# A change to a kernel

A Trainium2 kernel in Tile for eight cores. Each change is traced through the code before it is run; then its result is given, and at the end why.

## The inputs

From the reference program:

~~~python
D_MODEL = 1024
BATCH = 1
SEQ = 512
DEPTH = 1
PLE_DIM = 256
HEAD_DIM = 64
MOBA_HEADS = 8
MOBA_BLOCK = 256
MOBA_TOPK = 3
MOBA_Q_CHUNK = 32
NSA_HEADS = 8
NSA_KV_GROUPS = 2
NSA_HPG = NSA_HEADS // NSA_KV_GROUPS
NSA_CMP_LEN = 32
NSA_CMP_STRIDE = 16
NSA_CMP_HIDDEN = 2 * HEAD_DIM
NSA_SEL_BLOCK = 64
NSA_SEL_TOPN = 16
NSA_WINDOW = 512
NSA_Q_CHUNK = 64
WIN_Q_BLOCK = 128
REL_BUCKETS = 32
REL_MAX_DIST = 128
N_ATTN_HEADS = MOBA_HEADS + NSA_HEADS
MOBA_WIDTH = MOBA_HEADS * HEAD_DIM
NSA_WIDTH = NSA_HEADS * HEAD_DIM
NSA_KV_WIDTH = NSA_KV_GROUPS * HEAD_DIM
NSA_GATE_COLS = 3 * NSA_HEADS
MERGE_COLS = 2 * D_MODEL
IN_SIZES = (MOBA_WIDTH, MOBA_WIDTH, MOBA_WIDTH, NSA_WIDTH) + (NSA_KV_WIDTH,) * 6 + (NSA_GATE_COLS, MERGE_COLS)
IN_COLS = 3 * MOBA_WIDTH + NSA_WIDTH + 6 * NSA_KV_WIDTH + NSA_GATE_COLS + MERGE_COLS
D_FF = 128 * (-(-8 * D_MODEL // (3 * 128)))
CONV_W = 3
RMS_EPS = 1e-6
SCALE = HEAD_DIM ** -0.5
kernel_name = 'hybrid_moba_nsa_convffn_ple'
~~~

The reference program's inputs, by name, type and shape, before any split over the cores:

~~~text
x: bfloat16 [1, 512, 1024]
p: bfloat16 [1, 1, 512, 256]
rel_bias: bfloat16 [16, 32]
attn_norm: bfloat16 [1, 1024]
w_in: bfloat16 [1, 1024, 4888]
moba_q_gain: bfloat16 [1, 64]
moba_k_gain: bfloat16 [1, 64]
nsa_q_gain: bfloat16 [1, 64]
nsa_k_gain: bfloat16 [1, 3, 64]
cmp_pos_k: bfloat16 [1, 32, 64]
cmp_w1_k: bfloat16 [1, 2048, 128]
cmp_w2_k: bfloat16 [1, 128, 64]
cmp_pos_v: bfloat16 [1, 32, 64]
cmp_w1_v: bfloat16 [1, 2048, 128]
cmp_w2_v: bfloat16 [1, 128, 64]
w_br_moba: bfloat16 [1, 512, 1024]
w_br_nsa: bfloat16 [1, 512, 1024]
w_o: bfloat16 [1, 1024, 1024]
ffn_norm: bfloat16 [1, 1024]
w_up: bfloat16 [1, 1024, 5632]
conv_w: bfloat16 [1, 3, 5632]
conv_b: bfloat16 [1, 5632]
w_down: bfloat16 [1, 2816, 1024]
w_ple_gate: bfloat16 [1, 1024, 1024]
w_ple: bfloat16 [1, 256, 1024]
~~~

## The kernel

This version passes the check below. Parts that the changes do not touch are left out, as marked.

~~~python
import math
import ml_dtypes
import numpy as np
import concourse.bass as bass
from concourse import mybir
RG = [list(range(8))]
BF = mybir.dt.bfloat16
F16 = mybir.dt.float16
F32 = mybir.dt.float32
AF = mybir.ActivationFunctionType
ALU = mybir.AluOpType
AX = mybir.AxisListType
# ... lines 13 to 25 left out
def _onehot():
    d = np.arange(113)
    b = _bucket(d)
    oh = np.zeros((32, 113), np.float32)
    oh[b, d] -= 1.0
    oh[31, :] += 1.0
    return np.concatenate([oh[:, ::-1], oh], 1)
def kernel(tc, ins, outs):
    nc = tc.nc
    mm = nc.tensor.matmul
    tr = nc.tensor.transpose
    act = nc.scalar.activation
    ET = mybir.EngineType
    ident_np = np.eye(128, dtype=np.float32)
    blk = np.zeros((128, 128), np.float32)
    blk[:64, :64] = 1.0
    blk[64:, 64:] = 1.0
    c16 = nc.inline_tensor(np.concatenate([ident_np, blk, ident_np[::-1]], 1).astype(np.float16), name="c16")
    oh_d = nc.inline_tensor(_onehot().astype(ml_dtypes.bfloat16), name="oh_d")
    i24 = nc.inline_tensor(np.eye(24, dtype=np.float32).astype(np.float16), name="i24")
    NB = 1376
    with (
        tc.sbuf_pool(name="const", bufs=1) as C,
        tc.sbuf_pool(name="work", bufs=2) as W,
        tc.sbuf_pool(name="att", bufs=3) as A,
        tc.psum_pool(name="ps", bufs=1) as PS,
        tc.tile_pool(name="dram", bufs=1, space=bass.MemoryType.DRAM) as D,
        nc.allow_low_precision(reason="fp16/bf16 operands with fp32 accumulation"),
# ... lines 54 to 60 stand in the diff
        k16 = C.tile([128, 384], F16, name="k16")
        nc.scalar.dma_start(out=k16[:], in_=c16[:, :])
        id16 = k16[:, 0:128]
        blk16 = k16[:, 128:256]
        flip = k16[:, 256:384]
        rbT = C.tile([32, 2, 8], BF, name="rbT")
        nc.scalar.dma_start(out=rbT[:], in_=ins["rel_bias"].rearrange("(a h) b -> b a h", a=2))
        nc.scalar.preload_act_table_set("natural_log_exp_and_others")
        x_in = ins["x"][0].rearrange("(t p) d -> p t d", p=128)
        xt = C.tile([128, 4, 1024], BF, name="xt", tag="s1")
        for t in range(4):
            load(out=xt[:, t], in_=x_in[:, t])
        rows = C.tile([8, 128], BF, name="rows")
        nc.gpsimd.dma_start(out=rows[:], in_=ins["attn_norm"][0].rearrange("(k p) -> k p", p=128))
        oh = C.tile([32, 226], BF, name="oh")
        nc.gpsimd.dma_start(out=oh[:], in_=oh_d[:, :])
        rows2 = C.tile([20, 128], BF, name="rows2")
        nc.vector.memset(rows2[:], 0.0)
        nc.gpsimd.dma_start(out=rows2[0:1, 0:64], in_=ins["moba_q_gain"][:, :])
        nc.gpsimd.dma_start(out=rows2[0:1, 64:128], in_=ins["nsa_q_gain"][:, :])
        nc.gpsimd.dma_start(out=rows2[2:3, 0:64], in_=ins["moba_k_gain"][:, :])
        nc.gpsimd.dma_start(out=rows2[1:4, 64:128], in_=ins["nsa_k_gain"][0])
        nc.gpsimd.dma_start(out=rows2[4:12, :], in_=ins["ffn_norm"][0].rearrange("(k p) -> k p", p=128))
# ... lines 84 to 91 stand in the diff
        nc.vector.memset(bsb[:, 1008:NB], 0.0)
        pid = nc.sync.partition_id()
        gid = pid // 4
        qid = pid % 4
        ppid = nc.gpsimd.partition_id()
        apid = nc.scalar.partition_id()
        vq8 = (vpid % 4) * 8
        aq8 = (apid % 4) * 8
        vg4 = (vpid // 4) * 4
        win = ins["w_in"][0]
        winp = win.rearrange("(k p) n -> p k n", p=128)
        wm = C.tile([128, 8, 664], BF, name="wm", tag="s4")
        w1 = C.tile([128, 2, 4, 128], BF, name="w1")
        nc.gpsimd.dma_start(out=wm[:, :, 448:472], in_=winp[:, :, 2816:2840])
        for s_, nm in enumerate(("cmp_pos_k", "cmp_pos_v")):
            nc.gpsimd.dma_start(
                out=rows2[12 + 4 * s_ : 16 + 4 * s_, :],
                in_=ins[nm][0].rearrange("(i a) d -> i (a d)", a=2)[bass.ds((ppid % 4) * 4, 4), :],
            )
        sel = C.tile([24, 3], F16, name="sel")
        nc.gpsimd.dma_start(
            out=sel[:],
            in_=i24[:, :].rearrange("r (j h) -> r j h", j=3)[:, :, bass.ds(ppid, 1)].rearrange("r j o -> r (j o)"),
        )
        w2 = C.tile([128, 2, 64], BF, name="w2")
        nc.gpsimd.dma_start(out=w2[:, 0], in_=ins["cmp_w2_k"][0])
        nc.gpsimd.dma_start(out=w2[:, 1], in_=ins["cmp_w2_v"][0])
        def load_wm(items):
            for dst, off, own in items:
                load(
                    out=wm[:, :, dst : dst + 64],
                    in_=winp[:, :, off : off + 512][:, :, bass.ds((pid if own else gid) * 64, 64)],
                )
        load_wm([(0, 0, 1), (64, 1536, 1), (128, 512, 1), (192, 2304, 0)])
        bdr = D.tile([2, NB], BF, name="bdr")
        rv = C.tile([128, 2, 256], BF, name="rv", tag="m1")
        cbT = C.tile([31, 512], BF, name="cbT")
        strip = C.tile([128, 2, 512], BF, name="strip")
        nc.gpsimd.memset(strip[:, :, 0:256], 0.0)
        vext = C.tile([128, 3, 4, 65], F16, name="vext")
        nc.gpsimd.memset(vext[:, :, :, 64:65], 1.0)
        vce = C.tile([31, 65], F16, name="vce")
        nc.gpsimd.memset(vce[:, 64:65], 1.0)
        wmg = C.tile([128, 8, 256], BF, name="wmg")
        wbr = C.tile([128, 2, 4, 1024], BF, name="wbr")
        wo = C.tile([128, 8, 1024], BF, name="wo")
        wup = C.tile([128, 8, 2, 352], BF, name="wup")
        wdn = C.tile([128, 3, 1024], BF, name="wdn")
        wpl = C.tile([128, 2, 1024], BF, name="wpl")
        wpg = C.tile([128, 8, 1024], BF, name="wpg")
        KD = [128, 128, 96]
        def load_br():
            nc.vector.memset(wbr[0:1, 0, 0, 0:1], 0.0)
            for k in range(0, 4, 2):
                for a, nm in enumerate(("w_br_moba", "w_br_nsa")):
                    load(out=wbr[:, a, k : k + 2], in_=ins[nm][0].rearrange("(k p) n -> p k n", p=128)[:, k : k + 2])
# ... lines 148 to 154 stand in the diff
                    load(out=wup[:, k : k + 4, a, :], in_=up_src[:, k : k + 4, a, bass.ds(pid * 352, 352)])
# ... lines 156 to 163 stand in the diff
        po = C.tile([64, 256], BF, name="po")
        cwr = C.tile([4, 2, 352], BF, name="cwr")
        hT = C.tile([128, 8, 512], F16, name="hT", tag="s2")
        gcol = C.tile([128, 28], F32, name="gcol")
        pos16 = C.tile([128, 8], F16, name="pos16")
        gq = C.tile([128, 1], F32, name="gq")
        xs_, tp_ = {}, {}
        def xstat(t):
            junk = W.tile([128, 1024], BF, name="junk", tag="f1")
            ss = W.tile([128, 1], F32, name="ss")
            act(junk[:], xt[:, t], AF.Square, accum_out=ss[:])
            ln = W.tile([128, 1], F32, name="ln")
            act(ln[:], ss[:], AF.Ln, bias=epst[:], scale=1.0 / 1024)
            rs = W.tile([128, 1], F32, name="rs")
            act(rs[:], ln[:], AF.Exp, scale=-0.5)
            xs_[t] = rs
        def xscale(t):
            xs = W.tile([128, 1024], F16, name="xs")
            nc.vector.tensor_scalar(out=xs[:], in0=xt[:, t], scalar1=xs_[t][:], scalar2=None, op0=ALU.mult)
            xs_[t] = xs
        def xtr(t):
            tp = bank("a", [128, 8, 128], F16)
# ... lines 186 to 218 stand in the diff
                   rhs=hT[:, k, hf * 256 : hf * 256 + 256], start=(k == 0), stop=(k == 7))
        def proj(ps, c0, m):
            for k in range(8):
                mm(ps[0:m], lhsT=wm[:, k, c0 : c0 + m], rhs=hT[:, k, :], start=(k == 0), stop=(k == 7))
        def norm1(ps, lo):
# ... lines 224 to 232 stand in the diff
            return rsv
        def norm3(ps, lo, gain, rsv, name):
            out = C.tile([128, 512], F16, name=name)
            nc.vector.scalar_tensor_tensor(
# ... lines 237 to 258 stand in the diff
        nc.vector.tensor_copy(pos16[:], rps2[:, 12:20])
        nc.vector.tensor_scalar(out=gq[:], in0=gcol[:, 0:1], scalar1=-0.125, scalar2=None, op0=ALU.mult)
# ... lines 261 to 288 stand in the diff
        hsl = C.tile([128, 64], F32, name="hsl")
        hrec = C.tile([128, 8, 64], F32, name="hrec", tag="m2")
        gate = C.tile([128, 3, 4], F32, name="gate")
        yt = C.tile([128, 4, 128], F16, name="yt")
        ynsa = C.tile([128, 4, 64], F32, name="ynsa")
        pcT = C.tile([31, 4, 128], F16, name="pcT")
# ... lines 295 to 311 stand in the diff
                for i in range(4):
                    mm(hps[:, s_, 31:32], lhsT=w1[:, s_, i, :], rhs=pos16[:, s_ * 4 + i : s_ * 4 + i + 1], start=(i == 0), stop=(i == 3))
            nc.vector.tensor_copy(hsl[:], hps[:].rearrange("p a b -> p (a b)"))
            with tc.collective(replica_groups=RG, shared_outs=[hrec[:]], sems=1) as cc:
                (r,) = cc.sems
                inc = cc.remote_dma_broadcast_einops(hrec[:], hsl[:], remote_sem=r, repeat="R p f -> S p R f")
                cc.wait_inc(r, inc, acquire=[hrec[:]])
            load_br()
        def gates2():
            gps = bank("d", [128, 3, 4])
            for t in range(4):
                mm(gps[:, :, t], lhsT=glT[:, t * 128 : (t + 1) * 128], rhs=sel[:], start=True, stop=True)
            st["gps"] = gps
        def gates3():
            ge = C.tile([128, 3, 4], F32, name="ge")
# ... lines 327 to 339 stand in the diff
                (r,) = cc.sems
                inc = cc.remote_dma_broadcast_einops(
                    mgr[:].rearrange("p r a f -> p r (a f)"), mgs[:].rearrange("p r a f -> p r (a f)"),
                    remote_sem=r, rearrange="R p S f -> S p R f",
                )
                cc.wait_inc(r, inc, acquire=[mgr[:]])
        def stage1(u):
# ... lines 347 to 352 stand in the diff
            cm = A.tile([128, 1], F32, name="cm")
            nc.vector.tensor_tensor_reduce(
                out=cs[:, :n], in0=sp[:, :n], in1=strip[:, h, 384 - qt * 128 : 512], scale=1.0, scalar=3e38,
                op0=ALU.add, op1=ALU.min, accum_out=cm[:],
            )
            pe = A.tile([128, 512], F16, name="pe")
            act(pe[:, :n], cs[:, :n], AF.Exp, scale=-1.0, bias=cm[:])
            st[u] = pe
        def stage2(u):
            qt, ai = units[u]
            pt = bank("b", [128, 4, 128], F16)
            for j in range(qt + 1):
                tr(pt[:, j], st[u][:, j * 128 : (j + 1) * 128], id16)
            pts = A.tile([128, 4, 128], F16, name="pts")
            if u % 2:
                nc.vector.tensor_copy(pts[:, : qt + 1], pt[:, : qt + 1])
            else:
                act(pts[:, : qt + 1], pt[:, : qt + 1], AF.Copy)
            st[u] = pts
# ... lines 372 to 378 stand in the diff
            pp_ = po_t[qt]
            den = A.tile([128, 3], F32, name="den")
            nc.vector.reciprocal(den[:], pp_[:, :, 64])
            nc.vector.tensor_tensor(out=den[:, 1:3], in0=den[:, 1:3], in1=gate[:, 1:3, qt], op=ALU.mult)
            act(yt[:, qt, 0:64], pp_[:, 0, 0:64], AF.Copy, scale=den[:, 0:1])
            o1 = A.tile([128, 64], F32, name="o1")
            act(o1[:], pp_[:, 1, 0:64], AF.Copy, scale=den[:, 1:2])
            nc.vector.scalar_tensor_tensor(
                out=ynsa[:, qt], in0=pp_[:, 2, 0:64], scalar=den[:, 2:3], in1=o1[:], op0=ALU.mult, op1=ALU.add
            )
        def cmp1():
            hs = C.tile([128, 64], F32, name="hs")
            nc.vector.tensor_reduce(
                out=hs[:], in_=hrec[:, bass.ds(vg4, 4), :].rearrange("p r f -> p f r"), axis=AX.X, op=ALU.add
            )
            hsv = hs[:].rearrange("p (a b) -> p a b", a=2)
            hx = C.tile([128, 2, 31], F32, name="hx")
            nc.vector.tensor_tensor(out=hx[:], in0=hsv[:, :, 0:31], in1=hsv[:, :, 31:32].to_broadcast([128, 2, 31]), op=ALU.add)
            hz = C.tile([128, 2, 31], F32, name="hz")
            nc.vector.tensor_tensor(out=hz[:], in0=hx[:], in1=hx[:], op=ALU.mult)
            nc.vector.tensor_scalar(out=hz[:], in0=hz[:], scalar1=0.044715, scalar2=1.0, op0=ALU.mult, op1=ALU.add)
            nc.vector.scalar_tensor_tensor(
                out=hz[:], in0=hz[:], scalar=-2.0 * math.sqrt(2.0 / math.pi), in1=hx[:], op0=ALU.mult, op1=ALU.mult
            )
            nc.vector.tensor_scalar(out=hz[:], in0=hz[:], scalar1=80.0, scalar2=None, op0=ALU.min)
            st["hx"], st["hz"] = hx, hz
        def cmp2():
            act(st["hz"][:], st["hz"][:], AF.Exp)
        def cmp3():
            hx, hz = st["hx"], st["hz"]
            nc.vector.tensor_scalar(out=hz[:], in0=hz[:], scalar1=1.0, scalar2=None, op0=ALU.add)
            nc.vector.reciprocal(hz[:], hz[:])
            hid = C.tile([128, 2, 31], F16, name="hid")
            nc.vector.tensor_tensor(out=hid[:], in0=hx[:], in1=hz[:], op=ALU.mult)
            st["hid"] = hid
        def cmp4():
            kps = bank("d", [128, 32])
            mm(kps[64:128, 0:31], lhsT=w2[:, 0], rhs=st["hid"][:, 0], start=True, stop=True)
            vps = bank("d", [31, 64])
            mm(vps[:], lhsT=st["hid"][:, 1], rhs=w2[:, 1], start=True, stop=True)
            csq = C.tile([128, 31], F16, name="csq")
            act(csq[64:128], kps[64:128, 0:31], AF.Square, scale=0.125)
            kcr = C.tile([128, 31], F32, name="kcr")
            nc.vector.tensor_scalar(out=kcr[64:128], in0=kps[64:128, 0:31], scalar1=gcol[64:128, 1:2], scalar2=None, op0=ALU.mult)
            nc.vector.tensor_copy(vce[:, 0:64], vps[:])
            st["csq"], st["kcr"] = csq, kcr
        def cmp5():
            cms = bank("d", [128, 32])
            mm(cms[64:128, 0:31], lhsT=blk16[64:, 64:], rhs=st["csq"][64:128], start=True, stop=True)
            crs = C.tile([128, 31], F32, name="crs")
            act(crs[64:128], cms[64:128, 0:31], AF.Ln, bias=epst[64:128])
            act(crs[64:128], crs[64:128], AF.Exp, scale=-0.5)
            st["crs"] = crs
        def cmp6():
            kcT = C.tile([128, 31], F16, name="kcT")
            nc.vector.tensor_tensor(out=kcT[64:128], in0=st["kcr"][64:128], in1=st["crs"][64:128], op=ALU.mult)
            st["kcT"] = kcT
        def cmp7():
            sc = bank("d", [128, 4, 32])
            for t in range(4):
                mm(sc[:, t, 0:31], lhsT=qT[64:128, t * 128 : (t + 1) * 128], rhs=st["kcT"][64:128, :], start=True, stop=False)
                mm(sc[:, t, 0:31], lhsT=cbT[:, t * 128 : (t + 1) * 128], rhs=flip[0:31, 97:128], start=False, stop=True)
            st["sc"] = sc
        def cmp8():
            sc = st["sc"]
# ... lines 444 to 446 left out
            cce = C.tile([128, 4, 31], F32, name="cce")
            nc.vector.tensor_tensor(out=cce[:], in0=sc[:, :, 0:31], in1=ccm[:].unsqueeze(2).to_broadcast([128, 4, 31]), op=ALU.subtract)
            st["cce"] = cce
        def cmp9():
            pc = C.tile([128, 4, 31], F16, name="pc")
            act(pc[:], st["cce"][:], AF.Exp, scale=-1.0)
            st["pc"] = pc
        def cmp10():
            pcp = bank("d", [31, 4, 128], F16)
            for t in range(4):
                tr(pcp[:, t], st["pc"][:, t], id16)
            nc.vector.tensor_copy(pcT[:], pcp[:])
        def cmp11():
            ocm = bank("d", [128, 4, 65])
            for t in range(4):
                mm(ocm[:, t], lhsT=pcT[:, t], rhs=vce[:], start=True, stop=True)
            denc = C.tile([128, 4], F32, name="denc")
            nc.vector.tensor_scalar(out=denc[:], in0=ocm[:, :, 64], scalar1=0.5, scalar2=None, op0=ALU.max)
            nc.vector.reciprocal(denc[:], denc[:])
            nc.vector.tensor_tensor(out=denc[:], in0=denc[:], in1=gate[:, 0, :], op=ALU.mult)
# ... lines 467 to 485 stand in the diff
        n_u = len(units)
        for i in range(n_u + 3):
            if i < n_u:
                stage1(i)
            if 2 <= i < n_u + 2:
                stage2(i - 2)
            if 3 <= i < n_u + 3:
                stage3(i - 3)
            if i >= 6 and i % 3 == 0:
                stage4(i // 3 - 2)
            for f_ in fill.get(i, ()):
                f_()
        stage4(3)
        nc.vector.tensor_tensor(out=yt[:, :, 64:128], in0=st["oc"][:], in1=ynsa[:], op=ALU.add)
        yT = C.tile([128, 512], F16, name="yT")
        yp = bank("b", [128, 512], F16)
        for t in range(4):
            tr(yp[:, t * 128 : (t + 1) * 128], yt[:, t], id16)
        nc.vector.tensor_copy(yT[:, 0:256], yp[:, 0:256])
        act(yT[:, 256:512], yp[:, 256:512], AF.Copy)
        yR = C.tile([128, 8, 64], F16, name="yR")
        with tc.collective(replica_groups=RG, shared_outs=[yR[:]], sems=1) as cc:
            (r,) = cc.sems
            inc = cc.remote_dma_broadcast_einops(
                yR[:], yT[:].rearrange("p (s f) -> p s f", s=8), remote_sem=r, rearrange="R p S f -> S p R f"
# ... lines 511 to 516 stand in the diff
        nc.gpsimd.dma_start(out=po[:], in_=ins["p"][0, 0])
        nc.gpsimd.dma_start(
            out=cwr[0:3], in_=ins["conv_w"][0].rearrange("j (a c) -> j a c", a=2)[:, :, bass.ds(ppid * 352, 352)]
        )
        nc.gpsimd.dma_start(
            out=cwr[3:4], in_=ins["conv_b"].rearrange("j (a c) -> j a c", a=2)[:, :, bass.ds(ppid * 352, 352)]
        )
        xop = bank("a", [128, 8, 64])
        for k in range(8):
            mm(xop[:, k], lhsT=xo[:, k * 128 : (k + 1) * 128], rhs=id16[0:64, 0:64], start=True, stop=True)
        xT = C.tile([128, 8, 64], F32, name="xT")
        nc.vector.tensor_copy(xT[:], xop[:])
        cwp = bank("b", [128, 6, 4])
        TT = [(0, 0, 128), (1, 0, 128), (0, 128, 128), (1, 128, 128), (0, 256, 96), (1, 256, 96)]
        for i, (a, c0, m) in enumerate(TT):
            mm(cwp[0:m, i], lhsT=cwr[:, a, c0 : c0 + m], rhs=id16[0:4, 0:4], start=True, stop=True)
        cw = C.tile([128, 6, 4], F32, name="cw")
        nc.vector.tensor_copy(cw[:, 0:4], cwp[:, 0:4])
        nc.vector.tensor_copy(cw[0:96, 4:6], cwp[0:96, 4:6])
        ptp = bank("a", [128, 2, 64])
        for k in range(2):
            mm(ptp[:, k], lhsT=po[:, k * 128 : (k + 1) * 128], rhs=id16[0:64, 0:64], start=True, stop=True)
        pT = C.tile([128, 2, 64], BF, name="pT")
        nc.vector.tensor_copy(pT[:], ptp[:])
        ya = C.tile([128, 4, 64], F16, name="ya")
        yb = C.tile([128, 4, 64], F16, name="yb")
# ... lines 543 to 545 left out
        act(yb[0:64], yRv[64:128, :, 0], AF.Copy)
        act(yb[64:128], yRv[64:128, :, 1], AF.Copy)
# ... lines 548 to 550 left out
        for hh in range(2):
            for a, yy in ((0, ya), (1, yb)):
                t_ = bank("ab"[a], [128, 4, 64])
                for n_ in range(4):
                    nn = hh * 4 + n_
                    for j in range(4):
                        mm(t_[:, n_], lhsT=wbr[:, a, j, nn * 128 : (nn + 1) * 128], rhs=yy[:, j], start=(j == 0), stop=(j == 3))
                tb[hh, a] = t_
        mT = C.tile([128, 8, 64], F16, name="mT")
        for hh in range(2):
            gab = []
            for a in range(2):
                g_ = C.tile([128, 4, 64], F32, name="gab%d%d" % (a, hh), tag=("m1", "m2", "m3", "gab")[hh * 2 + a])
                nc.vector.scalar_tensor_tensor(
                    out=g_[:], in0=thg[:, a * 4 + hh * 2 : a * 4 + hh * 2 + 2].rearrange("p r i f -> p (r i) f"),
                    scalar=1.0, in1=tb[hh, a][:], op0=ALU.add, op1=ALU.mult,
                )
                gab.append(g_)
            nc.vector.tensor_tensor(out=mT[:, hh * 4 : hh * 4 + 4], in0=gab[0][:], in1=gab[1][:], op=ALU.add)
        x1 = C.tile([128, 8, 64], F32, name="x1")
        x1q = C.tile([128, 8, 64], F16, name="x1q")
        x1g = C.tile([128, 8, 64], F32, name="x1g", tag="m4")
# ... lines 573 to 579 stand in the diff
                    mm(ops[:, n_], lhsT=wo[:, k, nn * 128 : (nn + 1) * 128], rhs=mT[:, k], start=(k == 0), stop=(k == 7))
            nc.vector.scalar_tensor_tensor(out=x1[:, hs_], in0=ops[:], scalar=0.5, in1=xT[:, hs_], op0=ALU.mult, op1=ALU.add)
# ... lines 582 to 605 stand in the diff
            nc.gpsimd.memset(u_[:, 0:2], 0.0)
        pend = None
        dps = {}
        def down(n_, ks):
            for i in ks:
                mm(dps[n_][:], lhsT=wdn[0 : KD[i], i, n_ * 128 : (n_ + 1) * 128], rhs=gt[0 : KD[i], i], start=(i == 0), stop=(i == 2))
        ups = {}
        def upmm(i, ks):
            a, c0, m = TT[i]
            if i not in ups:
                ups[i] = bank("a", [128, 512])
            for k in ks:
                mm(ups[i][0:m], lhsT=wup[:, k, a, c0 : c0 + m],
                   rhs=h2a[k // 4][:, :, (k % 4) * 64 : (k % 4) * 64 + 64], start=(k == 0), stop=(k == 7))
        for i, (a, c0, m) in enumerate(TT):
            if i == 0:
                upmm(0, range(4))
                upmm(1, range(4))
                upmm(0, range(4, 8))
                upmm(1, range(4, 8))
            elif i >= 2:
                upmm(i, range(8))
            up = ups[i]
            u = ub[i % 2]
            act(u[0:m, 2:514], up[0:m], AF.Copy)
            t0 = W.tile([128, 512], F32, name="t0", tag="f0")
            act(t0[0:m], up[0:m], AF.Identity, scale=cw[0:m, i, 2:3], bias=cw[0:m, i, 3:4])
            if pend is not None:
                pend()
                pend = None
            t1 = W.tile([128, 512], F32, name="t1", tag="f1")
# ... lines 637 to 658 stand in the diff
            i_ = dps[n_][:].rearrange("p (s f) -> p s f", s=8)
            if n_ % 2:
# ... lines 661 to 721 stand in the diff
~~~

## The check

Each version is built for the chip and then run in the instruction-level simulator with its race detector on. The run must end, and the outputs must be finite and agree with the reference within bounds. A version can fail by a data race, a semaphore race, a deadlock, NaN or inf, wrong values, a read of memory that it has not written, or a refusal by the build. The simulator fills memory that was never written with NaN and refuses most reads of bytes that still belong to an earlier tile. Tile gives a tile its slot at its first write; tiles of one tag take their slots in the order in which the code first writes them, while other ready work may be reordered; a deadlock over slots is found when the kernel is built.

## Change 1, to the kernel above

~~~diff
--- before.py
+++ after.py
@@ -54,7 +54,7 @@
         nc.allow_non_contiguous_dma(reason="small strided parameter loads"),
     ):
         def bank(tag, shape, dt=F32):
-            return PS.tile(shape, dt, tag=tag, name="bank_" + tag, bufs=2)
+            return PS.tile(shape, dt, tag=tag, name="bank_" + tag, bufs={"a": 2, "b": 2, "c": 1, "d": 2, "m": 1}[tag])
         sched = tc.manual_schedule(engines={ET.PE, ET.Activation, ET.DVE, ET.SP})
         sched.__enter__()
         load = nc.sync.dma_start
@@ -84,8 +84,9 @@
         vpid = nc.vector.partition_id()
         epst = C.tile([128, 1], F32, name="epst")
         nc.vector.memset(epst[:], EPS)
-        ones16 = C.tile([128, 128], F16, name="ones16")
-        nc.vector.memset(ones16[:], 1.0)
+        ones = C.tile([128, 512], F16, name="ones")
+        nc.vector.memset(ones[:], 1.0)
+        ones16 = ones[:, 0:128]
         bsb = C.tile([2, NB], BF, name="bsb")
         nc.vector.memset(bsb[:, 0:143], 0.0)
         nc.vector.memset(bsb[:, 256:895], BIG)
@@ -148,7 +149,8 @@
             for k in range(0, 8, 2):
                 load(out=wo[:, k : k + 2], in_=ins["w_o"][0].rearrange("(k p) n -> p k n", p=128)[:, k : k + 2])
         def load_ffn():
-            nc.vector.memset(wup[0:1, 0, 0, 0:1], 0.0)
+            nc.vector.memset(wpl[0:1, 0, 0:1], 0.0)
+            load(out=wpl[:], in_=ins["w_ple"][0].rearrange("(k p) n -> p k n", p=128))
             up_src = ins["w_up"][0].rearrange("(k p) (a c) -> p k a c", p=128, a=2)
             for a in range(2):
                 for k in range(0, 8, 4):
@@ -156,8 +158,7 @@
             for i in range(3):
                 load(out=wdn[0 : KD[i], i, :], in_=ins["w_down"][0, bass.ds(pid * 352 + i * 128, KD[i]), :])
         def load_ple():
-            nc.vector.memset(wpl[0:1, 0, 0:1], 0.0)
-            load(out=wpl[:], in_=ins["w_ple"][0].rearrange("(k p) n -> p k n", p=128))
+            nc.vector.memset(wpg[0:1, 0, 0:1], 0.0)
             for k in range(0, 8, 2):
                 load(out=wpg[:, k : k + 2], in_=ins["w_ple_gate"][0].rearrange("(k p) n -> p k n", p=128)[:, k : k + 2])
         xo = C.tile([64, 1024], BF, name="xo")
@@ -186,33 +187,39 @@
             for k in range(8):
                 tr(tp[:, k], xs_[t][:, k * 128 : (k + 1) * 128], id16)
             tp_[t] = tp
-        def xev(t):
+        def xev(t, nd=8):
+            ts_ = slice(t * 128, (t + 1) * 128)
             nc.vector.tensor_tensor(
-                out=hT[:, :, t * 128 : (t + 1) * 128], in0=tp_[t][:],
-                in1=gcol[:, 20:28].unsqueeze(2).to_broadcast([128, 8, 128]), op=ALU.mult,
-            )
+                out=hT[:, 0:nd, ts_], in0=tp_[t][:, 0:nd],
+                in1=gcol[:, 20 : 20 + nd].unsqueeze(2).to_broadcast([128, nd, 128]), op=ALU.mult,
+            )
+            for k in range(nd, 8):
+                act(hT[:, k, ts_], tp_[t][:, k], AF.Copy, scale=gcol[:, 20 + k : 21 + k])
         for t in range(4):
             xstat(t)
         tab = C.tile([32, 2], BF, name="tab")
         nc.vector.tensor_copy(tab[:].unsqueeze(2), rbT[:, :, bass.ds(vpid, 1)])
-        bp = bank("c", [2, 226])
-        mm(bp[:], lhsT=tab[:], rhs=oh[:], start=True, stop=True)
-        nc.vector.tensor_copy(bsb[:, 143:256], bp[:, 0:113])
-        nc.vector.tensor_copy(bsb[:, 895:1008], bp[:, 113:226])
-        load(out=bdr[:], in_=bsb[:])
-        load_wm([(256, 2048, 0), (320, 2560, 0), (384, 2176, 0)])
-        for h in range(2):
-            src = bdr[h : h + 1, 0:256]
-            load(out=rv[:, h], in_=bass.AP(tensor=src.tensor, offset=src.offset, ap=[[1, 128], [1, 256]]))
-        src = bdr[1:2, 384:896]
-        load(out=cbT[:], in_=bass.AP(tensor=src.tensor, offset=src.offset, ap=[[16, 31], [1, 512]]))
-        load_wm([(472, 1024, 1), (536, 2432, 0), (600, 2688, 0)])
-        for s_, nm in enumerate(("cmp_w1_k", "cmp_w1_v")):
-            load(out=w1[:, s_], in_=ins[nm][0].rearrange("(i p) h -> p i h", p=128)[:, bass.ds(qid * 4, 4), :])
-        load(out=wmg[:], in_=winp[:, :, 2840:4888][:, :, bass.ds(pid * 256, 256)])
-        rps = bank("c", [128, 8])
-        mm(rps[:], lhsT=rows[:], rhs=id16[0:8, 0:8], start=True, stop=True)
-        nc.vector.tensor_copy(gcol[:, 20:28], rps[:])
+        def bias_row():
+            bp = bank("m", [2, 226])
+            mm(bp[:], lhsT=tab[:], rhs=oh[:], start=True, stop=True)
+            nc.vector.tensor_copy(bsb[:, 143:256], bp[:, 0:113])
+            nc.vector.tensor_copy(bsb[:, 895:1008], bp[:, 113:226])
+        def load_rest():
+            load(out=bdr[:], in_=bsb[:])
+            load_wm([(256, 2048, 0), (320, 2560, 0), (384, 2176, 0)])
+            for h in range(2):
+                src = bdr[h : h + 1, 0:256]
+                load(out=rv[:, h], in_=bass.AP(tensor=src.tensor, offset=src.offset, ap=[[1, 128], [1, 256]]))
+            src = bdr[1:2, 384:896]
+            load(out=cbT[:], in_=bass.AP(tensor=src.tensor, offset=src.offset, ap=[[16, 31], [1, 512]]))
+            load_wm([(472, 1024, 1), (536, 2432, 0), (600, 2688, 0)])
+            for s_, nm in enumerate(("cmp_w1_k", "cmp_w1_v")):
+                load(out=w1[:, s_], in_=ins[nm][0].rearrange("(i p) h -> p i h", p=128)[:, bass.ds(qid * 4, 4), :])
+            load(out=wmg[:], in_=winp[:, :, 2840:4888][:, :, bass.ds(pid * 256, 256)])
+        def warm(n, tag):
+            wps = bank(tag, [128, 512])
+            for _ in range(n):
+                mm(wps[:], lhsT=ones16, rhs=ones[:], start=True, stop=True)
         def projh(ps, c0, m, hf):
             for k in range(8):
                 mm(ps[0:m, hf * 256 : hf * 256 + 256], lhsT=wm[:, k, c0 : c0 + m],
@@ -224,9 +231,11 @@
             sq = W.tile([128, 512], F16, name="sq", tag="h1")
             act(sq[lo:], ps[lo:], AF.Square, scale=0.125)
             return sq
-        def norm2(sq, lo):
-            ms = bank("c", [128, 512])
+        def norm2(sq, lo, tag):
+            ms = bank(tag, [128, 512])
             mm(ms[lo:], lhsT=blk16[lo:, lo:], rhs=sq[lo:], start=True, stop=True)
+            return ms
+        def norm2b(ms, lo):
             rsv = W.tile([128, 512], F32, name="rsv", tag="f0")
             act(rsv[lo:], ms[lo:], AF.Ln, bias=epst[lo:])
             act(rsv[lo:], rsv[lo:], AF.Exp, scale=-0.5)
@@ -237,22 +246,31 @@
                 out=out[lo:], in0=ps[lo:], scalar=gain[lo:], in1=rsv[lo:], op0=ALU.mult, op1=ALU.mult
             )
             return out
+        warm(6, "d")
         xscale(0)
         xtr(0)
+        rps = bank("c", [128, 8])
+        mm(rps[:], lhsT=rows[:], rhs=id16[0:8, 0:8], start=True, stop=True)
+        nc.vector.tensor_copy(gcol[:, 20:28], rps[:])
+        warm(1, "d")
         xscale(1)
         xtr(1)
         xev(0)
+        bias_row()
+        load_rest()
+        warm(1, "d")
         xscale(2)
+        xtr(2)
         xev(1)
-        xtr(2)
+        warm(1, "d")
         xscale(3)
-        xev(2)
         xtr(3)
+        xev(2, 5)
         psA = bank("b", [128, 512])
         psB = bank("b", [128, 512])
         projh(psA, 0, 128, 0)
         projh(psB, 128, 128, 0)
-        xev(3)
+        xev(3, 5)
         rps2 = bank("c", [128, 20])
         mm(rps2[:], lhsT=rows2[:], rhs=id16[0:20, 0:20], start=True, stop=True)
         nc.vector.tensor_copy(gcol[:, 0:20], rps2[:])
@@ -261,28 +279,32 @@
         projh(psA, 0, 128, 1)
         sqA = norm1(psA, 0)
         projh(psB, 128, 128, 1)
-        rsA = norm2(sqA, 0)
         sqB = norm1(psB, 0)
-        qT = norm3(psA, 0, gq, rsA, "qT")
+        msA = norm2(sqA, 0, "c")
+        rsA = norm2b(msA, 0)
         psC = bank("d", [128, 512])
         proj(psC, 256, 128)
-        rsB = norm2(sqB, 0)
+        qT = norm3(psA, 0, gq, rsA, "qT")
+        msB = norm2(sqB, 0, "m")
+        rsB = norm2b(msB, 0)
+        sqC = norm1(psC, 64)
         K2 = C.tile([128, 2, 488], F16, name="K2", tag="m3")
-        sqC = norm1(psC, 64)
-        kT = norm3(psB, 0, gcol[:, 2:3], rsB, "kT")
+        nc.vector.tensor_copy(K2[0:64, 0, :], psC[0:64, bass.ds(vq8, 488)])
+        nc.gpsimd.tensor_copy(K2[64:128, 0, 0:487], K2[0:64, 0, 1:488])
         for h in range(2):
             rvp = bank("a", [128, 256])
             mm(rvp[:], lhsT=flip, rhs=rv[:, h], start=True, stop=True)
             nc.vector.tensor_copy(strip[:, h, 256:512], rvp[:])
+        kT = norm3(psB, 0, gcol[:, 2:3], rsB, "kT")
         psD = bank("d", [128, 512])
         proj(psD, 384, 88)
-        rsC = norm2(sqC, 64)
-        nc.vector.tensor_copy(K2[64:128, 0, 0:487], psC[0:64, bass.ds(vq8 + 1, 487)])
-        act(K2[0:64, 0, 0:487], psC[0:64, bass.ds(aq8, 487)], AF.Copy)
-        wT = norm3(psC, 64, gcol[:, 3:4], rsC, "wT")
+        msC = norm2(sqC, 64, "c")
+        rsC = norm2b(msC, 64)
         def k2_rest():
-            nc.vector.tensor_copy(K2[64:128, 1, 0:487], psD[0:64, bass.ds(vq8 + 1, 487)])
-            act(K2[0:64, 1, 0:487], psD[0:64, bass.ds(aq8, 487)], AF.Copy)
+            nc.vector.tensor_copy(K2[0:64, 1, :], psD[0:64, bass.ds(vq8, 488)])
+            nc.gpsimd.tensor_copy(K2[64:128, 1, 0:487], K2[0:64, 1, 1:488])
+        def w_norm():
+            st["wT"] = norm3(psC, 64, gcol[:, 3:4], rsC, "wT")
         glT = C.tile([24, 512], F16, name="glT")
         def gates1():
             act(glT[:], psD[64:88, :], AF.Copy)
@@ -295,17 +317,18 @@
         mgs = C.tile([128, 8, 2, 64], F16, name="mgs", tag="m4")
         mgr = C.tile([128, 8, 2, 64], F16, name="mgr")
         mg_ps = {}
-        ATT = [(0, kT, 0), (64, kT, 1), (64, wT, 1)]
+        ATT = [(0, kT, 0), (64, kT, 1), (64, None, 1)]
         units = [(qt, ai) for qt in range(4) for ai in range(3)]
         st = {}
         po_t = {}
-        def vals(t):
-            pv = bank("d", [128, 192])
+        po_all = bank("c", [128, 2, 3, 65])
+        def vals(t, tag="d"):
+            pv = bank(tag, [128, 192])
             for k in range(8):
                 mm(pv[:], lhsT=hT[:, k, t * 128 : (t + 1) * 128], rhs=wm[:, k, 472:664], start=(k == 0), stop=(k == 7))
             nc.vector.tensor_copy(vext[:, :, t, 0:64], pv[:].rearrange("p (a d) -> p a d", a=3))
         def hidden():
-            hps = bank("d", [128, 2, 32])
+            hps = bank("b", [128, 2, 32])
             for s_ in range(2):
                 for i in range(4):
                     mm(hps[:, s_, 0:31], lhsT=w1[:, s_, i, :], rhs=K2[:, s_, 2 * i : 2 * i + 481 : 16], start=(i == 0), stop=(i == 3))
@@ -327,13 +350,14 @@
             act(ge[:], st["gps"][:], AF.Exp, scale=-1.0)
             nc.vector.tensor_scalar(out=ge[:], in0=ge[:], scalar1=1.0, scalar2=None, op0=ALU.add)
             nc.vector.reciprocal(gate[:], ge[:])
-        def mg_piece(j):
-            i, kq = divmod(j, 2)
-            if kq == 0:
-                mg_ps[i] = bank("d", [128, 512])
-            for k in range(kq * 4, kq * 4 + 4):
-                mm(mg_ps[i][:], lhsT=wmg[:, k, i * 128 : (i + 1) * 128], rhs=hT[:, k, :], start=(k == 0), stop=(k == 7))
-            if kq == 1:
+        def mg_piece(j0, j1):
+            for j in range(j0, j1):
+                mg_one(*divmod(j, 8))
+        def mg_one(i, k):
+            if k == 0:
+                mg_ps[i] = bank("m", [128, 512])
+            mm(mg_ps[i][:], lhsT=wmg[:, k, i * 128 : (i + 1) * 128], rhs=hT[:, k, :], start=(k == 0), stop=(k == 7))
+            if k == 7:
                 act(mgs[:, :, i, :], mg_ps[i][:].rearrange("p (s f) -> p s f", s=8), AF.Copy)
         def mg_send():
             with tc.collective(replica_groups=RG, shared_outs=[mgr[:]], sems=1) as cc:
@@ -347,6 +371,7 @@
             qt, ai = units[u]
             n = (qt + 1) * 128
             b, kt_, h = ATT[ai]
+            kt_ = st["wT"] if kt_ is None else kt_
             sp = bank("a", [128, 512])
             mm(sp[:, :n], lhsT=qT[b : b + 64, qt * 128 : (qt + 1) * 128], rhs=kt_[b : b + 64, 0:n], start=True, stop=True)
             cs = A.tile([128, 512], F32, name="cs")
@@ -372,7 +397,7 @@
         def stage3(u):
             qt, ai = units[u]
             if ai == 0:
-                po_t[qt] = bank("c", [128, 3, 65])
+                po_t[qt] = po_all[:, qt % 2]
             for j in range(qt + 1):
                 mm(po_t[qt][:, ai], lhsT=st[u][:, j], rhs=vext[:, ai, j, :], start=(j == 0), stop=(j == qt))
         def stage4(qt):
@@ -467,19 +492,20 @@
             oc = C.tile([128, 4, 64], F32, name="oc")
             nc.vector.tensor_tensor(out=oc[:], in0=ocm[:, :, 0:64], in1=denc[:].unsqueeze(2).to_broadcast([128, 4, 64]), op=ALU.mult)
             st["oc"] = oc
+        mgp = mg_piece
         fill = {
-            0: [k2_rest, lambda: vals(0)],
+            0: [k2_rest, w_norm, lambda: vals(0, "b")],
             1: [gates1, hidden],
-            2: [lambda: vals(1), gates2],
-            3: [gates3, lambda: vals(2)],
-            4: [lambda: vals(3)],
-            5: [cmp1, lambda: mg_piece(0)],
-            6: [cmp2, cmp3, lambda: mg_piece(1)],
-            7: [cmp4, lambda: mg_piece(2)],
-            8: [cmp5, cmp6, lambda: mg_piece(3), mg_send],
-            9: [cmp7],
-            10: [cmp8],
-            11: [cmp9],
+            2: [lambda: vals(1)],
+            3: [lambda: mgp(0, 3), gates2],
+            4: [gates3, lambda: vals(2)],
+            5: [cmp1, lambda: mgp(3, 6)],
+            6: [cmp2, lambda: mgp(6, 8)],
+            7: [cmp3, lambda: vals(3)],
+            8: [cmp4, lambda: mgp(8, 11)],
+            9: [cmp5, cmp6, lambda: mgp(11, 14)],
+            10: [cmp7, lambda: mgp(14, 16), mg_send],
+            11: [cmp8, cmp9],
             12: [cmp10],
             13: [cmp11],
         }
@@ -511,6 +537,7 @@
             )
             cc.wait_inc(r, inc, acquire=[yR[:]])
         nc.scalar.preload_act_table_set("gelu_apprx_tanh_and_others")
+        warm(8, "d")
         thg = C.tile([128, 8, 2, 64], F16, name="thg", tag="m5")
         act(thg[:], mgr[:], AF.Tanh, scale=0.5)
         nc.gpsimd.dma_start(out=xo[:], in_=ins["x"][0, bass.ds(ppid * 64, 64), :])
@@ -573,7 +600,7 @@
         s1 = bank("d", [128, 64])
         for hh in range(2):
             hs_ = slice(hh * 4, hh * 4 + 4)
-            ops = bank("c", [128, 4, 64])
+            ops = bank("cm"[hh], [128, 4, 64])
             for n_ in range(4):
                 nn = hh * 4 + n_
                 for k in range(8):
@@ -582,24 +609,30 @@
             act(x1q[:, hs_], x1[:, hs_], AF.Square, scale=1.0 / 32)
             nc.vector.tensor_tensor(out=x1g[:, hs_], in0=x1[:, hs_], in1=gcol[:, 4 + hh * 4 : 8 + hh * 4].unsqueeze(2).to_broadcast([128, 4, 64]), op=ALU.mult)
         for k in range(8):
-            mm(s1[:], lhsT=ones16[:], rhs=x1q[:, k], start=(k == 0), stop=(k == 7))
+            mm(s1[:], lhsT=ones16, rhs=x1q[:, k], start=(k == 0), stop=(k == 7))
         r1 = C.tile([128, 64], F32, name="r1")
         act(r1[:], s1[:], AF.Ln, bias=epst[:])
         act(r1[:], r1[:], AF.Exp, scale=-0.5)
         h2 = C.tile([128, 8, 64], F16, name="h2")
         h2t = C.tile([128, 2, 8, 256], F16, name="h2t", tag="s1")
         h2a = [h2t[:, i] for i in range(2)]
-        for hh in range(2):
-            hs_ = slice(hh * 4, hh * 4 + 4)
-            nc.vector.tensor_tensor(out=h2[:, hs_], in0=x1g[:, hs_], in1=r1[:].unsqueeze(1).to_broadcast([128, 4, 64]), op=ALU.mult)
-            with tc.collective(replica_groups=RG, shared_outs=[h2a[hh]], sems=1) as cc:
-                (r,) = cc.sems
+        with tc.collective(replica_groups=RG, shared_outs=[h2t[:]], sems=2) as cc:
+            for hh in range(2):
+                hs_ = slice(hh * 4, hh * 4 + 4)
+                nc.vector.tensor_tensor(out=h2[:, hs_], in0=x1g[:, hs_], in1=r1[:].unsqueeze(1).to_broadcast([128, 4, 64]), op=ALU.mult)
+                r = cc.sems[hh]
                 inc = cc.remote_dma_broadcast_einops(
                     h2a[hh], h2[:, hs_].rearrange("p k f -> p (k f)"), remote_sem=r, repeat="R p f -> S p R f"
                 )
                 cc.wait_inc(r, inc, acquire=[h2a[hh]])
         nc.scalar.preload_act_table_set("gelu_apprx_tanh_and_others")
-        load_ple()
+        pps = bank("b", [128, 8, 64])
+        for n_ in range(8):
+            for k in range(2):
+                mm(pps[:, n_], lhsT=wpl[:, k, n_ * 128 : (n_ + 1) * 128], rhs=pT[:, k], start=(k == 0), stop=(k == 1))
+        ppT = C.tile([128, 8, 64], F32, name="ppT", tag="m5")
+        nc.vector.tensor_scalar(out=ppT[:], in0=pps[:], scalar1=0.5, scalar2=None, op0=ALU.mult)
+        warm(7, "d")
         gt = C.tile([128, 3, 512], BF, name="gt")
         ub = [C.tile([128, 514], BF, name="ub%d" % i) for i in range(2)]
         for u_ in ub:
@@ -637,22 +670,18 @@
             nc.vector.scalar_tensor_tensor(out=t1[0:m], in0=u[0:m, 1:513], scalar=cw[0:m, i, 1:2], in1=t0[0:m], op0=ALU.mult, op1=ALU.add)
             t2 = W.tile([128, 512], BF, name="t2%d" % a)
             nc.vector.scalar_tensor_tensor(out=t2[0:m], in0=u[0:m, 0:512], scalar=cw[0:m, i, 0:1], in1=t1[0:m], op0=ALU.mult, op1=ALU.add)
+            if i == 0:
+                load_ple()
             if a == 0:
                 acts = W.tile([128, 512], BF, name="acts")
                 def pend(acts=acts, t2=t2, m=m):
                     act(acts[0:m], t2[0:m], AF.Gelu_apprx_tanh)
             else:
                 nc.vector.tensor_tensor(out=gt[0:m, i // 2], in0=acts[0:m], in1=t2[0:m], op=ALU.mult)
-        pps = bank("b", [128, 8, 64])
-        for n_ in range(8):
-            for k in range(2):
-                mm(pps[:, n_], lhsT=wpl[:, k, n_ * 128 : (n_ + 1) * 128], rhs=pT[:, k], start=(k == 0), stop=(k == 1))
-        ppT = C.tile([128, 8, 64], F32, name="ppT", tag="m5")
-        nc.vector.tensor_scalar(out=ppT[:], in0=pps[:], scalar1=0.5, scalar2=None, op0=ALU.mult)
         part = C.tile([128, 2, 8, 4, 64], BF, name="part", tag="s3")
         recv = C.tile([128, 2, 8, 256], BF, name="recv", tag="s2")
-        for n_ in range(5):
-            dps[n_] = bank("bbccd"[n_], [128, 512])
+        for n_ in range(8):
+            dps[n_] = bank("bbddcmaa"[n_], [128, 512])
             down(n_, (0, 1))
         def devac(n_):
             o_ = part[:, n_ // 4, :, n_ % 4, :]
@@ -661,61 +690,54 @@
                 nc.vector.tensor_copy(o_, i_)
             else:
                 act(o_, i_, AF.Copy)
-        def exch(hh):
-            with tc.collective(replica_groups=RG, shared_outs=[recv[:, hh]], sems=1) as cc:
-                (r,) = cc.sems
-                inc = cc.remote_dma_broadcast_einops(
-                    recv[:, hh], part[:, hh].rearrange("p s n f -> p s (n f)"), remote_sem=r, rearrange="R p S f -> S p R f"
-                )
-                cc.wait_inc(r, inc, acquire=[recv[:, hh]])
-        for n_ in range(8):
-            if n_ >= 5:
-                dps[n_] = bank("a", [128, 512])
-                down(n_, (0, 1, 2))
-            else:
+        with tc.collective(replica_groups=RG, shared_outs=[recv[:]], sems=2) as cc:
+            for n_ in range(8):
                 down(n_, (2,))
-            devac(n_)
-            if n_ == 3:
-                exch(0)
-        exch(1)
+                devac(n_)
+                if n_ % 4 == 3:
+                    hh = n_ // 4
+                    inc = cc.remote_dma_broadcast_einops(
+                        recv[:, hh], part[:, hh].rearrange("p s n f -> p s (n f)"), remote_sem=cc.sems[hh],
+                        rearrange="R p S f -> S p R f",
+                    )
+                    cc.wait_inc(cc.sems[hh], inc, acquire=[recv[:, hh]])
+        warm(8, "b")
         x2b = C.tile([128, 8, 64], F16, name="x2b")
         x2 = C.tile([128, 8, 64], F32, name="x2", tag="m3")
         sp2 = []
         for hh in range(2):
-            s_ = bank("b", [128, 256])
+            s_ = bank("cm"[hh], [128, 256])
             for rr in range(8):
                 mm(s_[:], lhsT=id16, rhs=recv[:, hh, rr], start=(rr == 0), stop=(rr == 7))
             sv = s_[:].rearrange("p (k f) -> p k f", k=4)
             nc.vector.tensor_tensor(out=x2b[:, hh * 4 : hh * 4 + 4], in0=sv, in1=x1[:, hh * 4 : hh * 4 + 4], op=ALU.add)
             sp2.append(sv)
-        oall = C.tile([64, 2, 8, 512], BF, name="oall", tag="s4")
-        gps_ = []
-        for hh in range(2):
-            gp = bank("c", [128, 4, 64])
-            for n_ in range(4):
-                nn = hh * 4 + n_
-                for k in range(8):
-                    mm(gp[:, n_], lhsT=wpg[:, k, nn * 128 : (nn + 1) * 128], rhs=x2b[:, k], start=(k == 0), stop=(k == 7))
-            gps_.append(gp)
-            if hh == 0:
-                for h3 in range(2):
-                    nc.vector.tensor_tensor(out=x2[:, h3 * 4 : h3 * 4 + 4], in0=sp2[h3], in1=x1[:, h3 * 4 : h3 * 4 + 4], op=ALU.add)
-            hs_ = slice(hh * 4, hh * 4 + 4)
-            th = W.tile([128, 4, 64], F32, name="th")
-            act(th[:], gp[:], AF.Tanh, scale=0.5)
-            nc.vector.scalar_tensor_tensor(out=th[:], in0=th[:], scalar=1.0, in1=ppT[:, hs_], op0=ALU.add, op1=ALU.mult)
-            x3 = W.tile([128, 4, 64], BF, name="x3")
-            nc.vector.tensor_tensor(out=x3[:], in0=th[:], in1=x2[:, hs_], op=ALU.add)
-            xp = bank("a", [64, 512])
-            for k in range(4):
-                mm(xp[:, k * 128 : (k + 1) * 128], lhsT=x3[:, k], rhs=id16, start=True, stop=True)
-            ob = C.tile([64, 512], BF, name="ob%d" % hh)
-            act(ob[:], xp[:], AF.Copy)
-            with tc.collective(replica_groups=RG, shared_outs=[oall[:, hh]], sems=1) as cc:
-                (r,) = cc.sems
-                inc = cc.remote_dma_broadcast_einops(oall[:, hh], ob[:], remote_sem=r, repeat="R p f -> S p R f")
-                cc.wait_inc(r, inc, acquire=[oall[:, hh]])
+        oall = C.tile([64, 4, 8, 256], BF, name="oall", tag="s4")
+        ob = C.tile([64, 4, 256], BF, name="ob")
+        with tc.collective(replica_groups=RG, shared_outs=[oall[:]], sems=4) as cc:
+            for q in range(4):
+                gp = bank("bbdd"[q], [128, 2, 64])
+                for n_ in range(2):
+                    nn = q * 2 + n_
+                    for k in range(8):
+                        mm(gp[:, n_], lhsT=wpg[:, k, nn * 128 : (nn + 1) * 128], rhs=x2b[:, k], start=(k == 0), stop=(k == 7))
+                if q == 0:
+                    for h3 in range(2):
+                        nc.vector.tensor_tensor(out=x2[:, h3 * 4 : h3 * 4 + 4], in0=sp2[h3], in1=x1[:, h3 * 4 : h3 * 4 + 4], op=ALU.add)
+                hs_ = slice(q * 2, q * 2 + 2)
+                th = W.tile([128, 2, 64], F32, name="th")
+                act(th[:], gp[:], AF.Tanh, scale=0.5)
+                nc.vector.scalar_tensor_tensor(out=th[:], in0=th[:], scalar=1.0, in1=ppT[:, hs_], op0=ALU.add, op1=ALU.mult)
+                x3 = W.tile([128, 2, 64], F16, name="x3")
+                nc.vector.tensor_tensor(out=x3[:], in0=th[:], in1=x2[:, hs_], op=ALU.add)
+                xp = bank("a", [64, 256], F16)
+                for k in range(2):
+                    tr(xp[:, k * 128 : (k + 1) * 128], x3[:, k], id16)
+                act(ob[:, q], xp[:], AF.Copy)
+                inc = cc.remote_dma_broadcast_einops(oall[:, q], ob[:, q], remote_sem=cc.sems[q], repeat="R p f -> S p R f")
+                cc.wait_inc(cc.sems[q], inc, acquire=[oall[:, q]])
+        for q in range(4):
             nc.sync.dma_start(
-                out=outs[0][0].rearrange("(r t) n -> t r n", r=8)[:, :, hh * 512 : (hh + 1) * 512], in_=oall[:, hh]
+                out=outs[0][0].rearrange("(r t) n -> t r n", r=8)[:, :, q * 256 : (q + 1) * 256], in_=oall[:, q]
             )
         sched.__exit__(None, None, None)
~~~

### Trace

1. Hunks in order.
- `bank` gives a2, b2, c1, d2, m1.
- `ones` becomes [128,512] and `ones16` a slice of it.
- `load_ffn` takes over the `wpl` load; `load_ple` keeps only `wpg`.
- `xev` splits between DVE and ACT.
- `bias_row`, `load_rest` and `warm` become functions; `bp` moves to tag m.
- `norm2` splits in two and takes a tag.
- The prologue is reordered, and the shifted half of `K2` is made by GpSimd.
- `w_norm` is deferred into `st["wT"]`.
- `po_all` holds two query tiles in one c bank.
- `vals` and `hidden` change tags, `mg_piece` is cut into single k steps, and `fill` is respaced.
- `warm(8, "d")` is added; `ops` uses c and m.
- Three pairs of collectives become single blocks with 2, 2 and 4 semaphores.
- `pps`/`ppT` move ahead of the up loop.
- All eight `dps` open together.
- The tail goes in four quarters, with fp16 transposes.

2. PSUM total: 2+2+1+2+1 = 8 banks, exactly the eight of a partition. Largest tiles: [128,512] F32 is 2048 bytes, `pps` 8·64·4 = 2048, `po_all` 2·3·65·4 = 1560, `tp` in fp16 8·128·2 = 2048. Each fits one bank.

3. SBUF growth: `ones` adds 768 bytes. `th` falls from 1024 to 512 in two slots, `x3` from 512 to 256 in two slots, which is 1536 saved. `ob` is 2048 against two of 1024. `oall` is 4·8·256·2 = 16384, as before. No net growth.

4. `wpl`: does `pps` read it before it is loaded? The call of `load_ffn` is in left-out lines. `wup` is read by `upmm(0, range(4))`, and every line from the h2 collective to the loop is printed without that call, so it lies earlier than `pps`. `wpl` is the first load in it. `wpg` is loaded at i == 0 of the up loop, before the `gp` matmuls.

5. Prologue slots. Tag a: `xtr(0)`, `xtr(1)`, `xev(0)`, `xtr(2)`, `xev(1)`, `xtr(3)`, `xev(2, 5)`. `xtr(2)` needs tile 0's reader, already written; `xtr(3)` needs `xev(1)`, also earlier. `gcol[:, 20:28]` is copied from `rps` before `xev(0)`. With nd=5, DVE writes k 0..4 and ACT k 5..7, so all eight of `hT` are covered. Both read one PSUM bank, which the PSUM page names as a collision if simultaneous; it is one tile, and Tile orders same-bank accesses of two engines within a tensor.

6. Tag c order: `rps`, `rps2`, `msA`, `msC`, `po_all`, `ops`, `dps[4]`, `s_`. `rps2` is consumed by the copies to `gcol` and `pos16` before `msA`. `rsA` reads `msA` before `msC`; `rsC` reads `msC` before `stage3(0)` first writes `po_all`. Tag m: `bp`, `msB`, `mg_ps[0]`, `mg_ps[1]`, `ops`, `dps[5]`, `s_`. `msB` is read by `rsB` long before i=3.

7. Can in-order engines close a loop here? PE: second half of psA and psB, `msA`, psC, `msB`, rvp, psD, `msC`. ACT: sqA, sqB, rsA, rsB, sqC, rsC. `msA` needs sqA; rsA needs `msA`; rsB needs `msB`, which follows psC; sqC needs psC. DVE: qT, K2 copy, strips, kT. Every edge points backwards in program order. For `rsv` (two slots), rsC takes rsA's slot after qT. `sq` has two: sqC takes sqA's after the `msA` matmul. No cycle.

8. `K2`: DVE writes [0:64, 0, :] from `psC[0:64, bass.ds(vq8, 488)]`; the largest start 24 gives 24+488 = 512, in range. GpSimd copies K2[0:64, 0, 1:488] to K2[64:128, 0, 0:487], so the upper half holds column vq8+1+c, matching the removed line. Column 487 of the upper half stays unwritten. `hidden` reads `2 * i : 2 * i + 481 : 16`, whose last column for i=3 is 486. Both operands are in SBUF, so the ban on PSUM does not apply. The copy shifts by 64 partitions; whether GpSimd takes different start partitions for input and output, the Trainium skill does not say outright. It says core k works on its own 16 partitions, which leaves a residual doubt. The dependency on DVE's write crosses engines, and Tile puts the wait.

9. `po_all` shares a bank between query tiles. On the PSUM page `first_mm` clears the bits of a whole bank, not the data. Each `stage3(u)` runs its j loop from start to finish on PE, so no two groups are open at once; finished sums keep their data. Reuse: `stage3(6)` at i=9 writes half 0, and `stage4(0)` read it at i=6. `stage3(9)` at i=12 writes half 1 after `stage4(1)` at i=9. Reads by DVE and ACT against PE writes are ordered within the one tensor.

10. Fill timing. `wT` is made in fill 0 and first read by `stage1(2)` at i=2. vals(0..3) at i=0, 2, 4, 7; first uses at i=3, 6, 9, 12. `gates3` at 4, `stage4(0)` at 6. mg pieces 0-3, 3-6, 6-8, 8-11, 11-14, 14-16 make 16 steps; `mg_ps[1]` begins at 8 after ACT's copy at step 7. `mg_send` follows step 15. cmp1..cmp11 keep their order, ending at 13 in a loop of 0..14. Tag d holds at most two live (kps and vps at i=8). Tag b: psA, psB, vals(0), hps, pt; kT reads psB before i=0.

11. Later banks. `dps` letters "bbddcmaa": b after `pps` and `tb[1,1]`, both read; d after s1 and warm, with s1 read by `r1`; a after ups[4] and ups[5], read by ACT inside the loop. Eight open groups sit in eight separate banks. Then `warm(8, "b")` needs devac(0), already written; `s_` on c and m need devac(4) and devac(5). `gp` takes b, b, d, d. `ppT` in m5 replaces `thg`, whose last reader is the gab loop.

12. `warm` writes a tile nobody reads, with `ones` memset in full beforehand: no unwritten bytes enter, and its release depends only on PE.

13. Collectives: does one wait accept another's increments? Each send has its own semaphore: `cc.sems[hh]`, `cc.sems[q]`, each with its own `inc` and `acquire`. `shared_outs` covers the whole tile, so readiness is stated once for all parts; old holders of s1, s2 and s4 (`xt`, `hT`, `wm`) are read out long before. A wait on part 0 needs only part 0 of the peers, and every core sends it first, so waiting before part 1 cannot cycle. Whether the builder accepts compute inside the block is not on the page.

14. Tail indices: `xp` is F16 and `x3` F16, so the transpose keeps its input dtype. [128,64] gives [64,128], twice for 256 columns. `ob[:, q]` goes to `oall[:, q]` as [64,8,256], then to columns q·256. `x2` is formed at q == 0 before its use, and th covers blocks 2q and 2q+1. Values match the former arithmetic.

15. Weighing: no fault has a line under it. The riskiest new access is the GpSimd copy into K2[64:128], closed for initialisation by the DVE copy of all 488 columns, and for its unwritten column by the read stopping at 486. Second are the multi-semaphore blocks, closed by one semaphore per send. The forecast is a pass, with some doubt on the builder's rules for both.

Verdict before the run: it passes the check (chance of passing: 77 in 100).

### Result

The version passed the check.

## Why change 1 passed

A near version deadlocked:

~~~text
concourse.bass_interp.DeadlockException: Deadlock detected!
Tile bank_d_375 (needed by I-376, InstMatmult from kernel.py::229) is waiting for a slot of tag 'd' of pool 'ps' (bufs=2); all of that tag's slots are held by bank_d_214, bank_d_346.
If the tiles on a line above must be live at the same time, raise bufs= for their tag or give some of them another tag.
Core 0, ins I-377, InstMatmult from kernel.py::229 deadlocked waiting for instruction I-376, InstMatmult from kernel.py::229 to start in instruction I-377
Core 0, ins I-378, InstMatmult from kernel.py::229 deadlocked waiting for instruction I-377, InstMatmult from kernel.py::229 to start in instruction I-378
[cut]
~~~

From that version to this one (the hunks that bear on the fault; 4 others are left out):

~~~diff
--- before.py
+++ after.py
@@ -217,6 +217,6 @@
                 load(out=w1[:, s_], in_=ins[nm][0].rearrange("(i p) h -> p i h", p=128)[:, bass.ds(qid * 4, 4), :])
             load(out=wmg[:], in_=winp[:, :, 2840:4888][:, :, bass.ds(pid * 256, 256)])
-        wps = bank("d", [128, 512])
-        def warm(n):
+        def warm(n, tag):
+            wps = bank(tag, [128, 512])
             for _ in range(n):
                 mm(wps[:], lhsT=ones16, rhs=ones[:], start=True, stop=True)
@@ -323,11 +323,11 @@
         po_t = {}
         po_all = bank("c", [128, 2, 3, 65])
-        def vals(t):
-            pv = bank("d", [128, 192])
+        def vals(t, tag="d"):
+            pv = bank(tag, [128, 192])
             for k in range(8):
                 mm(pv[:], lhsT=hT[:, k, t * 128 : (t + 1) * 128], rhs=wm[:, k, 472:664], start=(k == 0), stop=(k == 7))
             nc.vector.tensor_copy(vext[:, :, t, 0:64], pv[:].rearrange("p (a d) -> p a d", a=3))
         def hidden():
-            hps = bank("d", [128, 2, 32])
+            hps = bank("b", [128, 2, 32])
             for s_ in range(2):
                 for i in range(4):
@@ -495,6 +495,6 @@
         mgp = mg_piece
         fill = {
-            0: [k2_rest, lambda: vals(0)],
-            1: [w_norm, gates1, hidden],
+            0: [k2_rest, w_norm, lambda: vals(0, "b")],
+            1: [gates1, hidden],
             2: [lambda: vals(1)],
             3: [lambda: mgp(0, 3), gates2],
@@ -538,5 +538,5 @@
             cc.wait_inc(r, inc, acquire=[yR[:]])
         nc.scalar.preload_act_table_set("gelu_apprx_tanh_and_others")
-        warm(8)
+        warm(8, "d")
         thg = C.tile([128, 8, 2, 64], F16, name="thg", tag="m5")
         act(thg[:], mgr[:], AF.Tanh, scale=0.5)
@@ -633,5 +633,5 @@
         ppT = C.tile([128, 8, 64], F32, name="ppT", tag="m5")
         nc.vector.tensor_scalar(out=ppT[:], in0=pps[:], scalar1=0.5, scalar2=None, op0=ALU.mult)
-        warm(7)
+        warm(7, "d")
         gt = C.tile([128, 3, 512], BF, name="gt")
         ub = [C.tile([128, 514], BF, name="ub%d" % i) for i in range(2)]
~~~

The riskiest place is tag `"d"`, two slots, across `warm`, `psC` and `psD`. In the near version `wps = bank("d", [128, 512])` was made once, so one tile stayed live from the first `warm` call at least through `warm(7)`. The message names I-376, from kernel.py::229. Counting from the near diff's line numbers, that is the `mm` in `proj`. In the printed lines `proj` is called only for `psC` and `psD`, and `wps` is the one `"d"` tile before them, so the holders bank_d_214 and bank_d_346 are `wps` and `psC`, and bank_d_375 is `psD`.

`psC` frees only after `w_norm`, whose DVE work stood in fill 1 behind `k2_rest`, which reads `psD`. `wps` frees only after matmuls queued behind `psD`'s. Neither slot could free first, so the build found the cycle.

Here `warm(n, tag)` takes a tile per call. PE alone writes it and nothing reads it, so `psC` and `psD` follow earlier warm tiles that are already releasable. `w_norm` now precedes `vals(0, "b")`, and `vals(1)` is the next `"d"` tile. Left in the old order, `vals(0)` on `"d"` would have waited for `psC` or `psD` ahead of their last readers `w_norm` and `gates1` (not run).

The rule comes from the message: a tile waits while live tiles hold all its tag's slots.

The trace in hindsight. Step 12 decided it: a warm tile's "release depends only on PE". But tag d was never walked through `warm`, `psC`, `psD`, `w_norm` and `vals(1)`. Step 7 lists PE, ACT and DVE without those slots, and step 10 counts d only within the fills.

Step 14, "Values match the former arithmetic", is false in rounding: `x3` was BF and is now F16.

Step 13 speaks of "waiting before part 1". `cc.wait_inc` here executes nothing and holds no engine: it declares a count, and this core's later accesses of the buffers in `acquire=` wait for it. The conclusion that this cannot cycle stands.

The bank total (8), the 16 mg steps and column 486 recount correctly. Step 4 rests on left-out lines for the `load_ffn` call.

The pass settles, for build and simulator, the doubts on the GpSimd partition shift in step 8 and on compute inside a collective in step 13; it settles nothing about the chip.

To carry over. When a scratch PSUM tile becomes shared across calls, or a tile's last reader moves later, list that tag's tiles in first-write order and check that each slot's last access, read or write, is queued before anything that needs the next tile.
